# A change to a kernel

A Trainium2 kernel in Tile. Each change is traced through the code before it is run; then its result is given, and at the end why.

## The inputs

From the reference program:

~~~python
D_MODEL = 2048
BATCH = 1
SEQ = 256
DEPTH = 2
GRID_W = 64
N_MIXERS = 2
HEAD_DIM = 128
A_HEADS = 16
A_KV_HEADS = 4
ROPE_THETA = 10000.0
A_Q_BLOCK = 128
A_QKV_WIDTH = (A_HEADS + 2 * A_KV_HEADS) * HEAD_DIM
B_GROUPS = ((128, 1), (512, 4), (2048, 16))
B_HEADS_PER_GROUP = 8
B_Q_BLOCK = 64
B_WIDTH = len(B_GROUPS) * B_HEADS_PER_GROUP * HEAD_DIM
B_QKV_WIDTH = 3 * B_WIDTH
REL_BUCKETS = 32
REL_MAX_DISTANCE = 1024
D_FF = 5632
CONV_WIDTH = 3
EPS = 1e-6
NEG_INF = -1e30
N_A_LAYERS = (DEPTH + 1) // 2
N_B_LAYERS = DEPTH // 2
kernel_name = "hybrid_axial_gqa_dilated_convffn_encoder"
_drawn_inputs = setup_inputs
def setup_inputs(seed: int = 0) -> dict:
    key = jax.random.key(seed)
    ks = jax.random.split(key, 16)
    f32 = jnp.float32
    nrm = lambda k, shape, sc: jax.random.normal(k, shape, f32) * sc
    return {
        "x": jax.random.normal(ks[0], (BATCH, SEQ, D_MODEL), f32),
        "a_w_qkv": nrm(ks[1], (N_A_LAYERS, D_MODEL, A_QKV_WIDTH), D_MODEL ** -0.5),
        "a_w_o": nrm(ks[2], (N_A_LAYERS, A_HEADS * HEAD_DIM, D_MODEL), (A_HEADS * HEAD_DIM) ** -0.5),
        "a_q_gain": 1.0 + nrm(ks[3], (N_A_LAYERS, HEAD_DIM), 0.02),
        "a_k_gain": 1.0 + nrm(ks[4], (N_A_LAYERS, HEAD_DIM), 0.02),
        "b_w_qkv": nrm(ks[5], (N_B_LAYERS, D_MODEL, B_QKV_WIDTH), D_MODEL ** -0.5),
        "b_w_o": nrm(ks[6], (N_B_LAYERS, B_WIDTH, D_MODEL), B_WIDTH ** -0.5),
        "rel_bias": nrm(ks[7], (REL_BUCKETS, len(B_GROUPS) * B_HEADS_PER_GROUP), 0.5),
        "mix_norm": 1.0 + nrm(ks[8], (DEPTH, D_MODEL), 0.02),
        "ffn_norm": 1.0 + nrm(ks[9], (DEPTH, D_MODEL), 0.02),
        "w_up": nrm(ks[10], (DEPTH, D_MODEL, 2 * D_FF), D_MODEL ** -0.5),
        "conv_w": nrm(ks[11], (DEPTH, CONV_WIDTH, 2 * D_FF), CONV_WIDTH ** -0.5),
        "conv_b": nrm(ks[12], (DEPTH, 2 * D_FF), 0.01),
        "w_down": nrm(ks[13], (DEPTH, D_FF, D_MODEL), D_FF ** -0.5),
        "final_norm": 1.0 + nrm(ks[14], (D_MODEL,), 0.02),
    }
def setup_inputs(seed=0):
    import zlib
    import numpy as np
    out = dict(_drawn_inputs(seed))
    spreads = {}
    factors = {'a_q_gain': 8.0,
     'a_k_gain': 8.0,
     'mix_norm': 8.0,
     'conv_b': 5.507,
     'final_norm': 21.625,
     'ffn_norm': 4.929,
     'rel_bias': 3.565}
    for name, (base, spread) in spreads.items():
        noise = np.random.default_rng([zlib.crc32(name.encode()), seed]).standard_normal(out[name].shape)
        drawn = base * np.exp(spread * noise) if base else spread * noise
        out[name] = __import__('jax').numpy.asarray(drawn.astype(out[name].dtype))
    for name, factor in factors.items():
        out[name] = (out[name] * factor).astype(out[name].dtype)
    return out
~~~

## The kernel

This version passes the check below. Parts that the changes do not touch are left out, as marked.

~~~python
from contextlib import ExitStack
import concourse.bass as bass
import concourse.tile as tile
from concourse import mybir
from concourse._compat import with_exitstack
F32 = mybir.dt.float32
F32R = mybir.dt.float32r
AF = mybir.ActivationFunctionType
ALU = mybir.AluOpType
AX = mybir.AxisListType
P = 128
D = 2048
NT = 256
NKT = D // P
EPS = 1e-6
NPAIR = 11
NROW = 32 * NPAIR
HALVES = ((0, 6), (6, 11))
SCALE = 128.0 ** -0.5
NRAW, NHL = 4, 4
AHEAD = 60
NWARM = 11
QC = [(q, c) for q in range(4) for c in range(4)]
BY_POOL, BY_ACT, BY_DVE = QC[:7], QC[7:13], QC[13:]
@with_exitstack
def tile_encoder(ctx: ExitStack, tc: tile.TileContext, x, xT, w_a, w_ao, q_gain, k_gain, w_b, w_bo,
                 rel_bias, gains, w_up, conv, w_down, final_norm, rope, ident_c, onehot, out):
    nc = tc.nc
    PS = bass.MemoryType.PSUM
    cpool = ctx.enter_context(tc.tile_pool(name="cpool", bufs=1))
    hpool = ctx.enter_context(tc.tile_pool(name="hpool", bufs=1))
    spool = ctx.enter_context(tc.tile_pool(name="spool", bufs=1))
    small = ctx.enter_context(tc.tile_pool(name="small", bufs=2))
    accp = ctx.enter_context(tc.tile_pool(name="accp", bufs=4, space=PS))
    psp = ctx.enter_context(tc.tile_pool(name="psp", bufs=4, space=PS))
    dpool = ctx.enter_context(tc.tile_pool(name="dpool", bufs=1, space=bass.MemoryType.DRAM))
    ident = cpool.tile([P, P], F32, name="ident")
    gain = cpool.tile([P, 4, NKT], F32, name="gain")
    nhalf = cpool.tile([P, 8], F32, name="nhalf")
    act0 = cpool.tile([P, 8], F32, name="act0")
# ... lines 41 to 44 left out
    h = hpool.tile([P, 2, D], F32, name="h")
    small.tile([P, 8], F32, name="space", bufs=1)
    uid = [0]
    def nm(s):
        uid[0] += 1
        return f"{s}_{uid[0]}"
    def ps_tile():
        return psp.tile([P, 512], F32, tag="ps", name=nm("ps"))
    turn = [0]
    def copy(o, i):
        turn[0] ^= 1
        if turn[0]:
            nc.scalar.activation(o, i, AF.Copy)
        else:
            nc.vector.tensor_copy(o, i)
    pending, spare, beside = [], [], []
    def start(gen):
        if next(gen, StopIteration) is not StopIteration:
            pending.append(gen)
    def step(mid=False):
        if mid:
            beside[:] = [g for g in beside if next(g, StopIteration) is not StopIteration]
            return
        while pending:
            if next(pending[0], StopIteration) is not StopIteration:
                return
            pending.pop(0)
        if spare and next(spare[0], StopIteration) is StopIteration:
            spare.pop(0)
    def drain(keep=0):
        while len(pending) > keep or beside:
            step(True)
            if len(pending) > keep:
                step()
    extra, count = [None], [0]
    def raw_tile():
        count[0] += 1
        if extra[0] and count[0] % 3 == 0:
            pool, tags = extra[0]
            tags.append(tags.pop(0))
            return pool.tile([P, 2, 512], F32, tag=tags[0], name=nm("raw"), bufs=2 if len(tags) == 1 else 1)
        return spool.tile([P, 2, 512], F32, tag="raw", name=nm("raw"), bufs=NRAW)
    def of_m(x, m):
        return x[m] if isinstance(x, tuple) else x[:, m * P:(m + 1) * P]
    def feed(accs, lhs, kg, wap, first, last, by_m=False, pieces=1, mid=None, begun=()):
        raws, w = [], 2048 // pieces
        for i in range(max(pieces, 2)):
            if pieces < 4 or i % 2 == 0:
                raws.append(raw_tile())
            w = min(w, 1024)
            r = raws[-1].rearrange("p a c -> p (a c)")
            k = i % 2 if pieces == 4 else 0
            nc.sync.dma_start(r[:, k * w:(k + 1) * w], wap[:, i * w:(i + 1) * w])
            if mid is not None:
                mid(i)
        def mms(order):
            for m, kt in order:
                (wh, wl), j = hls[kt // 2], kt % 2
                xh, xl = lhs[4 * kg + kt][:2]
                st, sp = first and kt == 0 and m not in begun, last and kt == 3
                xh, xl = of_m(xh, m), of_m(xl, m)
                nc.tensor.matmul(accs[m], xh, wh[:, j, :], start=st, stop=False)
                nc.tensor.matmul(accs[m], xh, wl[:, j, :], start=False, stop=False)
                nc.tensor.matmul(accs[m], xl, wh[:, j, :], start=False, stop=sp)
        hls = []
        for s in range(2):
            wh = spool.tile([P, 2, 512], F32R, tag="wh", name=nm("wh"), bufs=NHL)
            wl = spool.tile([P, 2, 512], F32R, tag="wl", name=nm("wl"), bufs=NHL)
            r = raws[s]
            with tc.high_priority(offset=AHEAD):
                for i in range(max(pieces // 2, 1)):
                    c = slice(i, i + 1) if pieces == 4 else slice(0, 2)
                    nc.scalar.activation(wh[:, c], r[:, c], AF.Copy)
                    nc.vector.tensor_tensor(wl[:, c], r[:, c], wh[:, c].bitcast(F32), ALU.subtract)
            hls.append((wh, wl))
            if not by_m:
                for kt in (2 * s, 2 * s + 1):
                    mms([(m, kt) for m in range(2)])
                    step(kt % 2 == 0)
        if by_m:
            mms([(m, kt) for m in range(2) for kt in range(4)])
    def new_acc():
        return [accp.tile([P, 512], F32, tag="acc", name=nm("acc")) for _ in range(2)]
    def project(w, n, lhs, kgs, by_m=False):
        accs = new_acc()
        for i, kg in enumerate(kgs):
            end = i == len(kgs) - 1
            feed(accs, lhs, kg, w[n, kg], i == 0, end, by_m and end)
        return accs
    def fast_unit(acc, pick, wap0, wap1, begun, end, spot):
        def load(wap, i):
            r = raw_tile()
            nc.sync.dma_start(r.rearrange("p a c -> p (a c)"), wap[:, i * 1024:(i + 1) * 1024])
            return r
        b11, b21, b22, b12 = load(wap0, 0), load(wap0, 1), load(wap1, 1), load(wap1, 0)
        t1, t2, t4 = (spot(i) for i in range(3))
        sums = {3: (t1, b11, b12), 5: (b12, b12, b22), 7: (t2, t1, b22), 6: (t4, t2, b21)}
        for i, (q, r) in enumerate(((1, b11), (2, b21), (3, b22), (5, t1), (7, b12), (6, t2), (4, t4))):
            wh = spool.tile([P, 2, 512], F32R, tag="wh", name=nm("wh"), bufs=NHL)
            wl = spool.tile([P, 2, 512], F32R, tag="wl", name=nm("wl"), bufs=NHL)
            with tc.high_priority(offset=AHEAD):
                if q in sums:
                    nc.vector.tensor_tensor(*sums[q], ALU.add)
                nc.scalar.activation(wh, r, AF.Copy)
                nc.vector.tensor_tensor(wl, r, wh.bitcast(F32), ALU.subtract)
            xh, xl = pick[q]
            for j in range(2):
                st = q not in begun and j == 0
                sp = q in end and j == 1
                nc.tensor.matmul(acc[q], xh[:, j], wh[:, j], start=st, stop=False)
                nc.tensor.matmul(acc[q], xh[:, j], wl[:, j], start=False, stop=False)
                nc.tensor.matmul(acc[q], xl[:, j], wh[:, j], start=False, stop=sp)
            begun.add(q)
            step(i % 2 == 0)
    def fold(acc, n0, n1, one, two):
        def hs(m, n):
            return h[:, m, n * 512:(n + 1) * 512]
        tt = nc.vector.tensor_tensor
        a, v, w, c = one[:, 0], one[:, 1], two[:, 0], two[:, 1]
        nc.scalar.activation(a, acc[1], AF.Copy)
        yield
        tt(v, acc[6], a, ALU.subtract)
        tt(w, acc[7], v, ALU.add)
        yield
        tt(c, acc[5], v, ALU.add)
        tt(v, acc[5], w, ALU.add)
        yield
        tt(hs(0, n0), hs(0, n0), a, ALU.add)
        tt(hs(1, n0), hs(1, n0), w, ALU.subtract)
        yield
        tt(hs(0, n1), hs(0, n1), c, ALU.add)
        tt(hs(1, n1), hs(1, n1), v, ALU.add)
    def pair(wd, ns, lhs, order, spot, folds, post, hurry=0, ready=None):
        (a2, a4), (a3, a8) = new_acc(), new_acc()
        acc, begun = {2: a2, 3: a3, 4: a4, 8: a8}, set()
        sides = [a2, a4], [a3, a8]
        fasts = [kg for kg, side in order if side is None]
        added = []
        def finish(side):
            add_residual(sides[side], ns[side])
            added.append(side)
        def closing():
            yield from fold(acc, *ns, *folds())
            for side in range(2 if post else 0):
                yield
                while side not in added:
                    yield
                post(ns[side])
        for i, (kg, side) in enumerate(order):
# ... lines 194 to 221 left out
    def project_last(w, n, lhs, kgs, first_done, last_done):
        accs = new_acc()
        for i, kg in enumerate(kgs[:-2]):
            feed(accs, lhs, kg, w[n, kg], i == 0, False)
        tail = []
        for kg in kgs[-2:]:
            hls = []
            for i in range(2):
                raw = raw_tile()
                wh, wl = (spool.tile([P, 2, 512], F32R, tag=t, name=nm(t), bufs=NHL) for t in ("wh", "wl"))
# ... lines 232 to 236 left out
            tail.append((kg, hls))
        def mms(o, m, cols, kg, hls, first, last):
            for kt in range(4):
                (wh, wl), j = hls[kt // 2], kt % 2
                xh, xl = lhs[4 * kg + kt][:2]
                xh, xl = of_m(xh, m), of_m(xl, m)
                nc.tensor.matmul(o, xh, wh[:, j, cols], start=first and kt == 0, stop=False)
                nc.tensor.matmul(o, xh, wl[:, j, cols], start=False, stop=False)
                nc.tensor.matmul(o, xl, wh[:, j, cols], start=False, stop=last and kt == 3)
        for i, (kg, hls) in enumerate(tail):
# ... lines 247 to 254 left out
        last_done(accs[1], parts)
    def project2(w, n0, n1, lhs, kgs, late, first_done, hook=None, cuts=(), drained=()):
        a0, a1 = new_acc(), new_acc()
        cuts = (0, *cuts, len(kgs) - late, len(kgs))
        for c0, c1 in zip(cuts, cuts[1:]):
            part, end = range(c0, c1), c1 == len(kgs)
            if end:
                drain()
                for gen in drained:
                    start(gen())
            for accs, n in ((a0, n0), (a1, n1)):
                for i in part:
                    kg = kgs[i]
                    mid = hook and hook(n == n0, kg)
                    feed(accs, lhs, kg, w[n, kg], i == 0, i == len(kgs) - 1,
                         pieces=4 if hook and i < 2 else 2 if hook else 1, mid=mid)
                if end and n == n0:
                    first_done(a0)
        return a1
    def split_in_order(hi, lo, src):
        tc.keep_in_program_order(nc.scalar.activation(hi, src, AF.Copy))
        tc.keep_in_program_order(nc.vector.tensor_tensor(lo, src, hi.bitcast(F32), ALU.subtract))
    def split(hi, lo, src):
        if lo is None:
            copy(hi, src)
            return
        nc.scalar.activation(hi, src, AF.Copy)
        nc.vector.tensor_tensor(lo, src, hi.bitcast(F32), ALU.subtract)
    def split_scaled(hi, lo, src, sc):
        nc.scalar.activation(hi, src, AF.Copy, scale=sc)
        if lo is None:
            return
        nc.vector.scalar_tensor_tensor(lo, src, sc, hi.bitcast(F32), ALU.mult, ALU.subtract)
    def mm3(o, lhsT, rhs, ls, rs, start, stop):
        (lh, ll), (rh, rl) = lhsT, rhs
        if ll is None:
            nc.tensor.matmul(o, lh[ls], rh[rs], start=start, stop=stop)
            return
        nc.tensor.matmul(o, lh[ls], rh[rs], start=start, stop=False)
        nc.tensor.matmul(o, lh[ls], rl[rs], start=False, stop=False)
        nc.tensor.matmul(o, ll[ls], rh[rs], start=False, stop=stop)
    def pair_tile(pool, shape, tag, bufs=1, whole=False):
        if whole:
            return pool.tile(shape, F32, tag=tag + "h", name=nm(tag), bufs=bufs), None
        return tuple(pool.tile(shape, F32R, tag=tag + c, name=nm(tag + c), bufs=bufs) for c in "hl")
    def new_hT(kt):
        t = hpool.tile([P, 2 * NT], F32R, tag=f"x{kt}", name=nm("xh"))
        return t[:, :NT], t[:, NT:], t
    def pair_slot(kt, shape, dt=F32, name="pr"):
        return hpool.tile(shape, dt, tag=f"a{kt // 2}", name=nm(name))
    def new_slots(kts):
        slots = {}
        for kt in kts[::2]:
            t = slots["t", kt] = pair_slot(kt, [P, 4, NT], F32R, "a")
            for j in range(2):
                slots[kt + j] = t[:, 2 * j], t[:, 2 * j + 1]
        return slots
    def sumsq_cols(ss, n, junk):
        for m in range(2):
            nc.scalar.activation(junk(), h[:, m, n * 512:(n + 1) * 512], AF.Square,
                                 accum_out=ss[:, m, n:n + 1])
    def quad_tile(pool, tag, bufs=1):
        return pool.tile([P, 4, 8, 32], F32, tag=tag, name=nm("quad"), bufs=bufs)
    def wide_tile(pool, tag, bufs=1):
        return pool.tile([P, 8, P], F32, tag=tag, name=nm("wide"), bufs=bufs)
    def quad_T(quad, at, src):
        nc.vector.transpose(quad[:, :, at, :], src.rearrange("p (x c t) -> p c x t", c=4, t=32))
    def quad_move(o, quad, qcs=QC):
        for q, c in qcs:
            nc.gpsimd.tensor_copy(o[32 * c:32 * c + 32, :, 32 * q:32 * q + 32],
                                  quad[32 * q:32 * q + 32, c])
    def block_T(o, s, b, g):
        rows, cols = slice(32 * g, 32 * g + 32), slice(32 * b, 32 * b + 32)
        nc.vector.transpose(o[cols].rearrange("p a (m t) -> p a m t", m=2)[:, :, :, rows],
                            s[rows].rearrange("p m (a c) -> p a m c", c=P)[:, :, :, cols])
    next_space = [None]
    def quad_place(o, quad, i0, i1):
        for i in range(i0, i1):
            q, c = QC[i]
            dst, src = o[32 * c:32 * c + 32, :, 32 * q:32 * q + 32], quad[32 * q:32 * q + 32, c]
            if i % 2:
                nc.scalar.activation(dst, src, AF.Copy)
            else:
                nc.gpsimd.tensor_copy(dst, src)
    def late_transpose(hT, n, g, pool, tag, new_quad):
        def put(kt, src):
            hT[kt] = new_hT(kt)
            split_scaled(*hT[kt][:2], src, gain[:, g, kt:kt + 1])
# ... lines 343 to 375 left out
    def rsqrt_mean(dst, ss, n, eps=EPS):
        w = ss.shape[-1]
        ms = small.tile([P, w], F32, tag="ms", name=nm("ms"))
        nc.vector.tensor_scalar(ms, ss, 1.0 / n, eps, op0=ALU.mult, op1=ALU.add)
        nc.gpsimd.tensor_tensor(dst, ms, nhalf[:, :w], ALU.pow)
    warm = spool.tile([P, 2, 512], F32R, tag="wl", name="warm", bufs=NHL)
    nc.vector.memset(warm[:, 0, :].bitcast(F32), 0.0)
    wps = ps_tile()
    for _ in range(NWARM):
        nc.tensor.matmul(wps, warm[:, 0, :P], warm[:, 0, :], start=True, stop=True)
    def finish_rstd(ss):
        tot = small.tile([P, 2], F32, tag="tot", name=nm("tot"))
        nc.vector.tensor_reduce(tot, ss, axis=AX.X, op=ALU.add)
        rstd = small.tile([P, 2], F32, tag="rstd", name=nm("rstd"))
        rsqrt_mean(rstd, tot, D)
        return rstd
    def add_residual(accs, n):
        for m in range(2):
            hs = h[:, m, n * 512:(n + 1) * 512]
            nc.vector.tensor_tensor(hs, accs[m], hs, ALU.add)
    def new_ss():
        return small.tile([P, 2, 4], F32, tag="ss", name=nm("ss"))
    def junk_of(pool):
        return lambda: pool.tile([P, 512], F32, tag="junk", name=nm("junk"))
    def load_taps(l):
        cr = spool.tile([P, 3, P], F32, tag="cr", name=nm("cr"), bufs=1)
        cw = spool.tile([P, NROW], F32, tag="cw", name=nm("cw"), bufs=1)
# ... lines 403 to 405 left out
        def turn():
            yield
            t = ps_tile()
            for a in range(3):
                w = min(P, NROW - a * P)
                nc.tensor.transpose(t[:, a * P:a * P + w], cr[:w, a, :], ident[:w, :w])
            nc.vector.tensor_copy(cw, t[:, :NROW])
        return cw, turn()
    def evac_scaled(pool, accs, rstd, bufs=2):
        o = pool.tile([P, 2, 512], F32, tag="stg", name=nm("stg"), bufs=bufs)
        for m in range(2):
            nc.scalar.activation(o[:, m, :], accs[m], AF.Copy, scale=rstd[:, m:m + 1])
        return o
    def ffn(l, hT, ss_in, cw, g_next, last, side=None):
        with tc.tile_pool(name=nm("fpool"), bufs=1) as fp:
# ... lines 421 to 423 left out
            wide_tile(fp, "cv")
            fp.tile([P, 6, 2, P], F32R, tag="sx", name=nm("sx"), bufs=2)
# ... lines 426 to 428 left out
            part = small.tile([P, 2], F32, tag="part", name=nm("part"), bufs=1)
            hTn, ss = {}, new_ss()
            fins = []
            def fin(c0, c1):
                return fins[c0 // 512][:, c0 % 512:(c1 - 1) % 512 + 1]
            def load_fin():
                for n in range(4):
                    fins.append(hpool.tile([P, 512], F32, tag=f"x{n}", name=nm("fin")))
                    nc.gpsimd.dma_start(fins[n], final_norm[n * 512:(n + 1) * 512].partition_broadcast(P))
            def tap(n, j, i):
                k = 16 * n + 4 * (0, 2, 1, 3)[i] + j
                return cw[:, k:k + 1]
            def u_tile(i):
                return fp.tile([P, 4 * 2 * 129], F32, tag=f"u{i}", name=nm("u"))
            us = []
            def spot(i):
                return u_tile(i)[:, :1024].rearrange("p (a c) -> p a c", a=2)
            def folds():
                return [fp.tile([P, 2, 512], F32, tag=t, name=nm("fold")) for t in ("stg", "st")]
            def new_us():
                us[:] = [u_tile(i).rearrange("p (j m t) -> p j m t", j=4, m=2) for i in range(3)]
                for u in us:
                    nc.gpsimd.memset(u[:, :, 0, P:], 0.0)
            def halves(v):
                return v.rearrange("p (m t) -> p m t", m=2)
            def conv(blk):
# ... lines 455 to 461 left out
                for j in range(4):
# ... lines 463 to 466 left out
                    if j == 1:
                        yield
            def turned(s, u, by_act=False):
                quad = quad_tile(fp, "quad", 2)
                for m in range(2):
                    quad_T(quad, slice(m, 8, 2), s[:, m])
                for i, (q, c) in enumerate(QC):
                    o = u[32 * c:32 * c + 32, :, :, 32 * q:32 * q + 32]
                    src = quad[32 * q:32 * q + 32, c].rearrange("p (j m) t -> p j m t", m=2)
                    if i % 2 == 0 or not by_act:
                        nc.gpsimd.tensor_copy(o, src)
                    else:
                        nc.scalar.activation(o, src, AF.Copy)
            def gate_gen(accs, blk, value):
                s = evac_scaled(fp, accs, rstd, 1)
                yield
                if value is None:
                    turned(s, blk[1])
                    return
                yield from product(value)
                with tc.issue_after(value[4].pop()):
                    turned(s, blk[1])
            def product(value, eng=nc.gpsimd):
                n, u, cv, cg, made, _, _ = value
                yield from conv((n, u, cv))
                made.append(eng.tensor_tensor(cv, cg, cv, ALU.mult).ins)
            def value_gen(accs, blk, gate, last):
                s = evac_scaled(fp, accs, rstd, 1)
                yield
                turned(s, blk[1], blk[0] - NPAIR in (HALVES[0][1] - 1, NPAIR - 1))
                for _ in range(1 if last else 4):
                    yield
                yield from conv(gate)
                nc.scalar.activation(gate[2], gate[2], AF.Silu)
                if last is not None:
                    yield
                    yield from act_split(last)
            def act_split(value):
                slots, k0 = value[5:]
                cv = value[2]
                if k0 // 4 in fast:
                    slots[-1 - k0 // 4], *parts = combined(cv, k0)
                    if hf == 1:
                        plain_too(k0, 20 + 2 * fast.index(k0 // 4), *parts)
                    ready.add(k0 // 4)
                    yield
                    return
                for j in range(4):
                    hi, lo = slots[k0 + j]
                    tc.keep_in_program_order(nc.scalar.activation(hi, cv[:, j, :], AF.Copy))
                    nc.vector.tensor_tensor(lo, cv[:, j, :], hi.bitcast(F32), ALU.subtract)
                    if j == 1:
                        yield
                ready.add(k0 // 4)
            def combined(cv, k0):
                v = cv.rearrange("p (b j) (m t) -> p b j m t", b=2, m=2)
                st = fp.tile([P, 4, 2, P], F32, tag="st", name=nm("st"))
                a11, a21, a12, a22 = v[:, 0, :, 0], v[:, 0, :, 1], v[:, 1, :, 0], v[:, 1, :, 1]
                for o, x, y in ((0, a21, a22), (2, a21, a11), (1, a11, st[:, 0]), (3, a12, st[:, 1])):
                    nc.vector.tensor_tensor(st[:, o], x, y, ALU.subtract)
                own = [pair_slot(k0 + 2 * i, [P, 4, 2, P], F32R, "s") for i in range(2)]
                sx = fp.tile([P, 6, 2, P], F32R, tag="sx", name=nm("sx"), bufs=2)
                hA, lA, hB, lB = sx[:, 0:2], sx[:, 2:4], sx[:, 4], sx[:, 5]
                split_in_order(*own, st)
                split_in_order(hA, lA, v[:, :, :, 0])
                split_in_order(hB, lB, a22)
# ... lines 533 to 535 left out
                return pick, v, sx
            def plain_too(k0, spot, v, sx):
                c = pair_slot(spot, [P, 2, 2, P], F32R, "c")
                split_in_order(c[:, 0], c[:, 1], v[:, 0, :, 1])
                for kt in range(4):
                    b, j = divmod(kt, 2)
                    one = (sx[:, 4, j], sx[:, 5, j]) if b else (c[:, 0, j], c[:, 1, j])
                    slots[k0 + kt] = (sx[:, b, j], one[0]), (sx[:, 2 + b, j], one[1])
            def flush(value):
                yield
                yield from product(value, nc.vector)
                ready.add("u")
                yield
                yield
                yield from act_split(value)
            def next_u():
                us.append(us.pop(0))
                return us[0]
            kgs = list(range(4))
            ready = set()
            for hf, (p0, p1) in enumerate(HALVES):
                slots = {}
                ready.clear()
                new_us()
                fast = (1, 2)
                last_value = None
                for p in range(p0, p1):
                    k0 = 4 * (p - p0)
                    slots.update(new_slots(range(k0, k0 + 4)))
                    cg = fp.tile([P, 4, NT], F32, tag="cg", name=nm("cg"))
                    cv = fp.tile([P, 4, NT], F32, tag="cv", name=nm("cv"))
                    gate, value = (p, next_u(), cg), (NPAIR + p, next_u(), cv, cg, [], slots, k0)
                    def gate_done(accs, gate=gate, last_value=last_value):
                        start(gate_gen(accs, gate, last_value))
                    if p == 0:
                        va = project2(w_up[l], 0, NPAIR, hT, kgs, 1, gate_done)
                    else:
                        gate_done(project(w_up[l], p, hT, kgs))
                        va = project(w_up[l], NPAIR + p, hT, kgs)
                    start(value_gen(va, value, gate, last_value))
                    last_value = value
                    if p == 1 and side is not None:
                        spare.append(side())
                start(flush(last_value))
                def post(n):
                    if hf == 1 and last:
                        for m in range(2):
                            hs = h[:, m, n * 512:(n + 1) * 512]
                            nc.scalar.activation(junk(), hs, AF.Square, accum_out=ss[:, m, n:n + 1])
                            nc.gpsimd.tensor_tensor(hs, hs, fin(n * 512, (n + 1) * 512), ALU.mult)
                        if n == 2:
                            nc.vector.tensor_reduce(part, ss[:, :, :3], axis=AX.X, op=ALU.add)
                            nc.vector.tensor_scalar(part, part, 1.0 / D, EPS, op0=ALU.mult, op1=ALU.add)
                    elif hf == 1:
                        sumsq_cols(ss, n, junk)
                        start(late_transpose(hTn, n, g_next, fp, "cg", lambda: quad_tile(fp, "quad", 2)))
                def done(accs, n):
                    add_residual(accs, n)
                    post(n)
                def square_into(hs, sc):
                    nc.vector.scalar_tensor_tensor(junk()[:, :hs.shape[-1]], hs, 1.0, hs, ALU.mult, ALU.mult,
                                                   accum_out=sc)
                def root(sc, base):
                    ms = small.tile([P, 1], F32, tag="ms", name=nm("ms"))
                    nc.vector.tensor_scalar(ms, sc, 1.0 / D, base, op0=ALU.mult, op1=ALU.add)
                    r = small.tile([P, 1], F32, tag="rstd", name=nm("rstd"))
                    nc.gpsimd.tensor_tensor(r, ms, nhalf[:, :1], ALU.pow)
                    return r
                outv = out.rearrange("(p m) c -> m p c", m=2)
                def put(m, c0, c1, how, r):
                    hs = h[:, m, c0:c1]
                    if how == "fin":
                        nc.vector.scalar_tensor_tensor(hs, hs, r, fin(c0, c1), ALU.mult, ALU.mult)
                    elif how == "act":
                        nc.scalar.activation(hs, hs, AF.Copy, scale=r)
                    else:
                        nc.vector.tensor_scalar(hs, hs, r, None, op0=ALU.mult)
                def send(m, c0, c1, eng):
                    eng.dma_start(outv[m, :, c0:c1], h[:, m, c0:c1])
                def first_out(acc):
                    hs = h[:, 0, 1536:]
                    nc.vector.tensor_tensor(hs, acc, hs, ALU.add)
                    square_into(hs, ss[:, 0, 3:4])
                    r = root(ss[:, 0, 3:4], part[:, 0:1])
                    put(0, 1536, 2048, "fin", r)
                    put(0, 0, 1024, "act", r)
                    put(0, 1024, 1536, "act", r)
                    send(0, 0, 1024, nc.sync)
                    send(0, 1024, 2048, nc.sync)
                def last_out(acc, parts):
                    hs = h[:, 1, 1536:]
                    nc.vector.tensor_tensor(hs, acc, hs, ALU.add)
                    s2 = small.tile([P, 2], F32, tag="s2", name=nm("s2"), bufs=1)
# ... lines 629 to 631 left out
                    base = small.tile([P, 1], F32, tag="base", name=nm("base"), bufs=1)
                    nc.vector.tensor_scalar(base, s2[:, 0:1], 1.0 / D, part[:, 1:2], op0=ALU.mult, op1=ALU.add)
                    nc.gpsimd.tensor_tensor(ha, ha, fin(1536, 1536 + NT), ALU.mult)
                    nc.vector.tensor_tensor(hb, parts[1], hb, ALU.add)
                    square_into(hb, s2[:, 1:2])
                    r = root(s2[:, 1:2], base)
# ... lines 638 to 641 left out
                    put(1, 1024, 1536 + NT, "dve", r)
                    send(1, 1024, 1536, nc.sync)
                    put(1, 1536 + NT, 2048, "fin", r)
                    send(1, 1536, 2048, nc.sync)
                np_ = p1 - p0
                wd = w_down[l][:, p0:p1]
                extra[0] = fp, ["raw2"]
                if last and hf == 1:
                    load_fin()
                rest = [kg for kg in range(np_) if kg not in fast]
                both = {kg: [(kg, 0), (kg, 1)] for kg in rest}
                f0, f1 = ([(kg, None)] for kg in fast)
                if hf == 0:
                    for ns in (0, 1), (2, 3):
                        pair(wd, ns, slots, both[0] + both[3] + [(4, 0)] + f0 + [(4, 1), (5, 0)] + f1 + [(5, 1)], spot, folds,
                             None, 3 * (ns[0] == 0), ready)
                    continue
                accs = new_acc()
                for kg in range(np_):
                    while kg not in ready:
                        step()
                    feed(accs, slots, kg, wd[0, kg], kg == 0, kg == np_ - 1)
                    for _ in range(3):
                        if pending:
# ... lines 666 to 680 left out
        return hTn, ss
    def out_proj(w, slots, kgs, late, g_next, junk, pool, tag, new_quad, cuts=(), units=None):
        hTn, ss = {}, new_ss()
        def post(n):
            sumsq_cols(ss, n, junk)
            start(late_transpose(hTn, n, g_next, pool, tag, new_quad))
        def done(accs, n):
            add_residual(accs, n)
            post(n)
# ... lines 690 to 704 left out
        return hTn, ss
    def recombined(kg, slots, own, tmp):
        (hi0, lo0), (hi1, lo1) = ([slots["t", kt][:, o::2, :] for o in range(2)] for kt in (4 * kg, 4 * kg + 2))
        r, st = tmp(), tmp()
        for b, (hi, lo) in enumerate(((hi0, lo0), (hi1, lo1))):
# ... lines 710 to 713 left out
        a11, a21, a12, a22 = v[:, 0, :, 0], v[:, 0, :, 1], v[:, 1, :, 0], v[:, 1, :, 1]
# ... lines 715 to 719 left out
        hi, lo = own(kg)
        split_in_order(hi, lo, st)
        hi, lo = (t.rearrange("p i (j t) -> p i j t", j=2) for t in (hi, lo))
        pick = {1: (hi0[:, :, :P], lo0[:, :, :P]), 2: (hi1[:, :, :P], lo1[:, :, :P]), 4: (hi1[:, :, P:], lo1[:, :, P:])}
# ... lines 724 to 726 left out
    def evac_split(pool, accs, rstd, whole=None):
        hi, lo = pair_tile(pool, [P, 2, 512], "v") if whole is None else (whole, None)
        for m in range(2):
            split_scaled(hi[:, m, :], lo if lo is None else lo[:, m, :], accs[m], rstd[:, m:m + 1])
        return hi, lo
# ... lines 732 to 744 left out
    def heads_T_dve(o, s, pool, tag):
        hi, lo = o
        t = hi if lo is None else pool.tile([P, 4, NT], F32, tag=tag, name=nm("tT"))
        for b in range(4):
            if b:
                yield
            for g in range(4):
                block_T(t, s, b, g)
        if lo is not None:
            split(hi, lo, t)
    def mixer_a():
        with tc.tile_pool(name="apool", bufs=1) as ap:
# ... lines 757 to 759 left out
            rp = ap.tile([P, 2, 2, P], F32, tag="pTh", name="rp", bufs=4)
            gbs = ap.tile([P, 4, P], F32, tag="pTl", name="gbs", bufs=4)
            tabs = {}
            rstd = []
            def tables():
                nc.sync.dma_start(rp, rope)
                for i, (nme, g) in enumerate((("k", k_gain), ("q", q_gain))):
                    gb = gbs[:, i, :]
                    nc.sync.dma_start(gb, g.partition_broadcast(P))
                    ct = ap.tile([P, 2, P], F32, name="ct_" + nme)
                    st = ap.tile([P, 2, P], F32, name="st_" + nme)
# ... lines 771 to 778 left out
            def load_xT(n):
                xt = ap.tile([P, 4, NT], F32, tag=("qTh", "qTl", "vh", "vl")[n], name=nm("xt"))
                def load(j0, j1):
                    nc.sync.dma_start(xt[:, j0:j1, :], xT[:, 4 * n + j0:4 * n + j1, :])
                def prep(j):
                    kt = 4 * n + j
                    hT[kt] = new_hT(kt)
                    split_scaled(*hT[kt][:2], xt[:, j, :], gain[:, 0, kt:kt + 1])
# ... lines 787 to 792 left out
                def mid(i):
                    if i < 3:
                        load(i + 1, i + 2)
                    prep(i)
                return mid
            def load_x(n):
                nc.sync.dma_start(h[:, :, n * 512:(n + 1) * 512],
                                  x[:, n * 512:(n + 1) * 512].rearrange("(p m) c -> p m c", m=2))
                sumsq_cols(ss_in, n, junk)
# ... lines 802 to 815 left out
            def qk_post(accs, which, keep, scale=1.0, spread=False):
                s = evac_scaled(ap, accs, rstd[0], 1)
                ct, st = tabs[which]
                ssq = small.tile([P, 8], F32, tag="ssq", name=nm("ssq"))
                r = small.tile([P, 8], F32, tag="rqk", name=nm("rqk"), bufs=3)
                ro = ap.tile([P, 2, 512], F32, tag="ro", name=nm("ro"))
                t2 = ap.tile([P, 2, 512], F32, tag="t2", name=nm("t2"))
# ... lines 823 to 848 left out
            def k_gen(accs):
                keep = []
                yield from qk_post(accs, "k", keep)
                ro, rk = keep
                yield
                for m in range(2):
                    kv = ro[:, m, :].rearrange("p (a c) -> p a c", a=4)
                    nc.vector.tensor_tensor(kv, kv, rk[:, 4 * m:4 * m + 4, None].to_broadcast([P, 4, P]),
                                            ALU.mult)
                yield
                yield from heads_T_dve(kT, ro, ap, "t2")
# ... lines 860 to 863 left out
            def attend(g, accs):
                keep = []
                yield from qk_post(accs, "q", keep, SCALE, g > 0)
                ro, rq = keep
                rqv = rq.rearrange("p (m a) -> p m a", m=2)
                qT = pair_tile(ap, [P, 4, NT], "qT")
                yield
                beside.append(weigh(g, ro, rq, rqv, qT))
            def weigh(g, ro, rq, rqv, qT):
# ... lines 873 to 875 left out
                for i in range(4):
# ... lines 877 to 881 left out
                    mx = small.tile([P, 2], F32, tag="mx", name=nm("mx"), bufs=3)
# ... lines 883 to 888 left out
                    l = small.tile([P, 2], F32, tag="l", name=nm("l"), bufs=3)
# ... lines 890 to 919 left out
            def new_pT():
                return pair_tile(ap, [P, 4, P], "pT", 4)
            def turn_pair(i, prs):
                quad = pair_slot(16 + i, [P, 4, 8, 32], name="quad")
                for j in range(2):
                    yield
                    quad_T(quad, slice(4 * j, 4 * j + 4), prs[j].rearrange("p m c -> p (m c)"))
                return quad
            def by_transfer(g, i, prs):
                quad = yield from turn_pair(i, prs)
                there = dpool.tile([P, 4, 256], F32, tag="there", name=nm("there"), bufs=3)
# ... lines 931 to 942 left out
                def pTs():
                    for j in range(2):
                        pT = new_pT()
                        split_in_order(*(t.rearrange("p x (q t) -> p q x t", q=4) for t in pT),
                                       o[:, :, 4 * j:4 * j + 4, :])
                        yield pT
                yield from times_v(g, i, pTs())
            def by_copies(g, i, prs):
                quad = yield from turn_pair(i, prs)
                o = pair_slot(20 + i, [P, 8, P], name="wide")
                quad_move(o, quad)
                for _ in range(3):
                    yield
                def pTs():
                    for j in range(2):
                        pT = new_pT()
                        split_in_order(*pT, o[:, 4 * j:4 * j + 4])
                        yield pT
                yield from times_v(g, i, pTs())
            def by_identity(g, i, prs):
                def pTs():
                    for j in range(2):
                        t = ps_tile().rearrange("p (x c) -> p x c", c=P)
                        for m in range(2):
                            for kt in range(2):
                                nc.tensor.transpose(t[:, 2 * m + kt, :], prs[j][:, m, kt * P:(kt + 1) * P], ident)
                        pT = new_pT()
                        split(*pT, t)
                        yield pT
                yield
                yield
                yield from times_v(g, i, pTs())
            for g in range(4):
                start(attend(g, project(w_a, g, hT, kgs)))
            return *out_proj(w_ao, slots, kgs, 1, 1, junk, ap, "t2",
                             lambda: pair_slot(16, [P, 4, 8, 32], name="quad"), (2,)), cw
    scr = dpool.tile([24, 1024], F32, name="scr")
    def bias_lines():
        oc, oh, ln = (pair_slot(kt, [P, 1024], dt, t) for kt, t, dt in ((18, "oc", F32), (20, "oh", F32R), (22, "ln", F32)))
        nc.gpsimd.dma_start(oc, onehot)
        rb = small.tile([P, 24], F32, name="rb", bufs=1)
        nc.gpsimd.memset(rb, 0.0)
        nc.gpsimd.memset(rb[32:33, :], -1e30)
        nc.gpsimd.dma_start(rb[:32, :], rel_bias)
        nc.gpsimd.tensor_copy(oh, oc)
        rh, rl = (small.tile([P, 24], F32R, name=t, bufs=1) for t in ("rh", "rl"))
        nc.gpsimd.tensor_copy(rh, rb)
        nc.gpsimd.tensor_tensor(rl, rb, rh.bitcast(F32), ALU.subtract)
        for c in range(2):
            for _ in range(2):
                yield
            t = ps_tile()
            for part in (rh, rl):
                nc.tensor.matmul(t[:24, :], part, oh[:, c * 512:(c + 1) * 512], start=part is rh, stop=part is rl)
            nc.vector.tensor_copy(ln[:24, (1 - c) * 512:(2 - c) * 512][:, ::-1], t[:24, :])
        yield
        nc.gpsimd.dma_start(scr, ln[:24, :])
    def mixer_b(hT, ss_in):
        with tc.tile_pool(name="bpool", bufs=1) as bp:
# ... lines 1002 to 1008 left out
            btg = bp.tile([P, 2, 4, P], F32, tag="btg", name="btg")
            def lines(first, start, n=4):
                return bass.AP(tensor=scr.tensor, offset=scr.offset + first * 1024 + start - (P - 1),
                               ap=[[1, P], [1024, n], [1, P]])
            def biases(hf, g):
                if g == 0:
                    bt0 = [bp.tile([P, 2, 2, NT], F32, tag=f"e{n}", name=nm("bt0")) for n in range(2)]
# ... lines 1016 to 1028 left out
            for hf in range(2):
                nmx = small.tile([P, 3, 8], F32, tag="nmx", name=nm("nmx"))
                lsum = small.tile([P, 3, 8], F32, tag="lsum", name=nm("lsum"))
                nmv = nmx.rearrange("p g (m a) -> p g m a", m=2)
                probs = []
                e = small.tile([P, 3, 8], F32, tag="e", name=nm("e"))
                def k_gen(accs, kT):
                    ks = evac_scaled(bp, accs, rstd)
                    yield
                    yield
                    yield from heads_T_dve(kT, ks, bp, "vl")
                def s_gen(g, accs, kT, bts, nmx=nmx, lsum=lsum, nmv=nmv, probs=probs, e=e):
# ... lines 1041 to 1045 left out
                    W = NT if g == 0 else P
                    for i in range(4):
# ... lines 1048 to 1053 left out
                        lg = bp.tile([P, 2, NT], F32, tag="lg", name=nm("lg"), bufs=2)
# ... lines 1055 to 1075 left out
                    mn = small.tile([P, 8], F32, tag="mn", name=nm("mn"))
# ... lines 1077 to 1086 left out
                def value_stage(hf=hf, probs=probs, e=e, vs=vs):
                    turned, pTs, outs = {}, {}, {}
                    def turn_heads(quad, n, heads, first):
                        for i in heads:
                            if n < 2:
# ... lines 1092 to 1102 left out
                    def place(quad, n):
                        o = wide_tile(bp, ("kTh", "kTl", "qTh", "qTl")[n])
                        if hf == 1 and n > 1:
                            quad_place(o, quad, 0, 16)
                        else:
                            quad_move(o, quad)
                        if n < 2:
                            for i in range(2):
                                turned[0, 2 * n + i] = o[:, 4 * i:4 * i + 4].rearrange("p x c -> p (x c)")
                        else:
                            for i in range(4):
                                turned[n - 1, i] = o[:, 2 * i:2 * i + 2].rearrange("p x c -> p (x c)")
                    def new_quad():
                        return quad_tile(bp, "stg", 2)
                    def round_head(i):
                        both = bp.tile([P, 2, 2 * NT], F32R, tag="pT", name=nm("pT"), bufs=2)
                        pTs[i] = hi, lo = both[:, 0], both[:, 1]
                        src = turned.pop((0, i))
                        tc.keep_in_program_order(nc.scalar.activation(hi, src, AF.Copy))
                        nc.vector.tensor_tensor(lo, src, hi.bitcast(F32), ALU.subtract)
# ... lines 1123 to 1177 left out
                v12 = [bp.tile([P, 2, 512], F32, tag=f"e{n}", name=nm("v12")) for n in range(2)]
                for g in range(3):
                    accs = project(w_b, 6 * g + 4 + hf, hT, kgs)
                    vs[g] = evac_split(bp, accs, rstd, v12[g - 1] if g else None)
                    if g == 0:
                        start(value_stage())
            def own(kg):
                return pair_tile(bp, [P, 4, NT], "qT" if kg else "kT")
            def tmp():
                return bp.tile([P, 4, NT], F32, tag="pT", name=nm("tmp"), bufs=2)
            def spot(i):
                t = ("vh", 1) if i == 0 else ("pT", 2)
                return bp.tile([P, 2, 512], F32, tag=t[0], name=nm("sum"), bufs=t[1])
            def folds():
                return [bp.tile([P, 2, 512], F32, tag=t, name=nm("fold")) for t in ("btg", "vh")]
            return *out_proj(w_bo, slots, [0, 2, 4, 1, 3, 5], 3, 3, junk, bp, "vl", lambda: quad_tile(bp, "stg", 2),
                             (), ((0, 2), own, tmp, spot, folds, (bp, ["e0", "e1"]))), cw
    hT, ss, cw = mixer_a()
    hT, ss = ffn(0, hT, ss, cw, 2, False, bias_lines)
    hT, ss, cw = mixer_b(hT, ss)
    ffn(1, hT, ss, cw, None, True)
def _bucket(rel):
    import numpy as np
    nb, exact = 16, 8
    n = np.abs(rel)
    nf = np.maximum(n, 1).astype(np.float32)
    big = exact + (np.log(nf / np.float32(exact)) / np.float32(np.log(1024 / exact))
                   * np.float32(nb - exact)).astype(np.int32)
    big = np.minimum(big, nb - 1)
    return np.where(rel > 0, nb, 0) + np.where(n < exact, n, big)
# ... lines 1208 to 1218 left out
    oh = np.zeros((P, 1024), np.float32)
# ... lines 1220 to 1227 left out
    return rope, np.eye(P, dtype=np.float32), oh
def _pack(w):
    k, n = w.shape
    return w.reshape(k // 512, 4, P, n // 512, 512).transpose(3, 0, 2, 1, 4).reshape(n // 512, k // 512, P, 2048)
def kernel(**inputs):
# ... lines 1233 to 1237 left out
    rope, eye, oh = _constants()
# ... lines 1239 to 1263 left out
    for name, v in ins:
        v = np.ascontiguousarray(v)
        arrays[f"in_{name}_dram"] = v
        args.append(nc.dram_tensor(f"in_{name}_dram", v.shape, mybir.dt.from_np(v.dtype), kind="ExternalInput").ap())
    args.append(nc.dram_tensor("out_0_dram", (NT, D), F32, kind="ExternalOutput").ap())
# ... lines 1269 to 1273 left out
~~~

## The check

Each version is built for the chip and then run in the instruction-level simulator with its race detector on. The run must end, and the outputs must be finite and agree with the reference within bounds. A version can fail by a data race, a semaphore race, a deadlock, NaN or inf, wrong values, a read of memory that it has not written, or a refusal by the build. The simulator fills memory that was never written with NaN and refuses most reads of bytes that still belong to an earlier tile. Tile gives a tile its slot at its first write; tiles of one tag take their slots in the order in which the code first writes them, while other ready work may be reordered; a deadlock over slots is found when the kernel is built.

## Change 1, to the kernel above

~~~diff
--- before.py
+++ after.py
@@ -1,4 +1,5 @@
 from contextlib import ExitStack
+from functools import partial
 import concourse.bass as bass
 import concourse.tile as tile
 from concourse import mybir
@@ -19,6 +20,8 @@
 SCALE = 128.0 ** -0.5
 NRAW, NHL = 4, 4
 AHEAD = 60
+UP = 1, 4, 6, 7, 10
+UP_ORDER = (1, 0), (2, 0), (3, 0), (1, 1), (0, None), (2, 1), (3, 1)
 NWARM = 11
 QC = [(q, c) for q in range(4) for c in range(4)]
 BY_POOL, BY_ACT, BY_DVE = QC[:7], QC[7:13], QC[13:]
@@ -137,7 +140,7 @@
             nc.sync.dma_start(r.rearrange("p a c -> p (a c)"), wap[:, i * 1024:(i + 1) * 1024])
             return r
         b11, b21, b22, b12 = load(wap0, 0), load(wap0, 1), load(wap1, 1), load(wap1, 0)
-        t1, t2, t4 = (spot(i) for i in range(3))
+        t1, t2, t4 = (b11, b22, b21) if spot is None else (spot(i) for i in range(3))
         sums = {3: (t1, b11, b12), 5: (b12, b12, b22), 7: (t2, t1, b22), 6: (t4, t2, b21)}
         for i, (q, r) in enumerate(((1, b11), (2, b21), (3, b22), (5, t1), (7, b12), (6, t2), (4, t4))):
             wh = spool.tile([P, 2, 512], F32R, tag="wh", name=nm("wh"), bufs=NHL)
@@ -151,9 +154,10 @@
             for j in range(2):
                 st = q not in begun and j == 0
                 sp = q in end and j == 1
-                nc.tensor.matmul(acc[q], xh[:, j], wh[:, j], start=st, stop=False)
-                nc.tensor.matmul(acc[q], xh[:, j], wl[:, j], start=False, stop=False)
-                nc.tensor.matmul(acc[q], xl[:, j], wh[:, j], start=False, stop=sp)
+                a, b = (x[j] if isinstance(x, tuple) else x[:, j] for x in (xh, xl))
+                nc.tensor.matmul(acc[q], a, wh[:, j], start=st, stop=False)
+                nc.tensor.matmul(acc[q], a, wl[:, j], start=False, stop=False)
+                nc.tensor.matmul(acc[q], b, wh[:, j], start=False, stop=sp)
             begun.add(q)
             step(i % 2 == 0)
     def fold(acc, n0, n1, one, two):
@@ -511,6 +515,7 @@
                     ready.add(k0 // 4)
                     yield
                     return
+                slots.update(new_slots(range(k0, k0 + 4)))
                 for j in range(4):
                     hi, lo = slots[k0 + j]
                     tc.keep_in_program_order(nc.scalar.activation(hi, cv[:, j, :], AF.Copy))
@@ -551,8 +556,63 @@
             def next_u():
                 us.append(us.pop(0))
                 return us[0]
+            picks = {}
+            def sums(kg, at, r, st):
+                hts = [hT[4 * kg + j][:2] for j in range(4)]
+                for j, (hi, lo) in enumerate(hts):
+                    nc.vector.tensor_tensor(r[:, j], hi.bitcast(F32), lo.bitcast(F32), ALU.add)
+                    if j == 1:
+                        yield
+                v = r.rearrange("p (b j) (m t) -> p b j m t", b=2, m=2)
+                st = st.rearrange("p i (j t) -> p i j t", j=2)
+                a11, a21, a12, a22 = v[:, 0, :, 0], v[:, 0, :, 1], v[:, 1, :, 0], v[:, 1, :, 1]
+                yield
+                for o, x, y in ((0, a21, a22), (2, a21, a11), (1, a11, st[:, 0]), (3, a12, st[:, 1])):
+                    nc.vector.tensor_tensor(st[:, o], x, y, ALU.subtract)
+                yield
+                own = [pair_slot(at + 2 * i, [P, 4, 2, P], F32R, "s") for i in range(2)]
+                split_in_order(*own, st)
+                pick = {q: tuple(tuple(hts[b + j][i][:, m * P:(m + 1) * P] for j in range(2)) for i in range(2))
+                        for q, b, m in ((1, 0, 0), (2, 2, 0), (4, 2, 1))}
+                for q, i in ((5, 0), (6, 1), (7, 2), (3, 3)):
+                    pick[q] = own[0][:, i], own[1][:, i]
+                picks[kg] = pick
+            def up_pair(p, order, gate_done):
+                (a2, a4), (a3, a8) = new_acc(), new_acc()
+                acc, begun = {2: a2, 3: a3, 4: a4, 8: a8}, set()
+                sides, ns = ((a2, a4), (a3, a8)), (p, NPAIR + p)
+                tt = nc.vector.tensor_tensor
+                for i, (kg, side) in enumerate(order):
+                    later = {s for _, s in order[i + 1:]}
+                    if side is None:
+                        acc.update({q: ps_tile() for q in (1, 5, 6, 7)})
+                        end = [q for q, s in ((1, None), (5, None), (6, None), (7, None), (2, 0), (4, 0), (3, 1))
+                               if not later & {None, s}]
+                        fast_unit(acc, picks[kg], *(w_up[l][n, kg] for n in ns), begun, end, None)
+                    else:
+                        mine = ((2, 4), (3, 8))[side]
+                        feed(sides[side], hT, kg, w_up[l][ns[side], kg], not begun.issuperset(mine),
+                             not later & {side, None}, begun=[m for m in range(2) if mine[m] in begun])
+                        begun.update(mine)
+                    if 0 in begun or not begun >= {1, 2} or later & {0, None}:
+                        continue
+                    begun.add(0)
+                    a, t = junk(), fp.tile([P, 2, 512], F32, tag="st", name=nm("fold"))
+                    v, w = t[:, 0], t[:, 1]
+                    nc.scalar.activation(a, acc[1], AF.Copy)
+                    tt(v, acc[6], a, ALU.subtract)
+                    tt(w, acc[7], v, ALU.add)
+                    tt(a2, a2, a, ALU.add)
+                    tt(a4, a4, w, ALU.subtract)
+                    gate_done((a2, a4))
+                    tt(v, acc[5], v, ALU.add)
+                    tt(w, acc[5], w, ALU.add)
+                tt(a3, a3, v, ALU.add)
+                tt(a8, a8, w, ALU.add)
+                return a3, a8
             kgs = list(range(4))
             ready = set()
+            extra[0] = fp, ["raw2"]
             for hf, (p0, p1) in enumerate(HALVES):
                 slots = {}
                 ready.clear()
@@ -561,14 +621,18 @@
                 last_value = None
                 for p in range(p0, p1):
                     k0 = 4 * (p - p0)
-                    slots.update(new_slots(range(k0, k0 + 4)))
                     cg = fp.tile([P, 4, NT], F32, tag="cg", name=nm("cg"))
                     cv = fp.tile([P, 4, NT], F32, tag="cv", name=nm("cv"))
                     gate, value = (p, next_u(), cg), (NPAIR + p, next_u(), cv, cg, [], slots, k0)
                     def gate_done(accs, gate=gate, last_value=last_value):
                         start(gate_gen(accs, gate, last_value))
+                    first = partial(sums, 0, (20, 16)[hf], cg, cv)
+                    if p == p0 and hf == 1:
+                        start(first())
                     if p == 0:
-                        va = project2(w_up[l], 0, NPAIR, hT, kgs, 1, gate_done)
+                        va = project2(w_up[l], 0, NPAIR, hT, kgs, 1, gate_done, None, (), [first])
+                    elif p in UP:
+                        va = up_pair(p, UP_ORDER, gate_done)
                     else:
                         gate_done(project(w_up[l], p, hT, kgs))
                         va = project(w_up[l], NPAIR + p, hT, kgs)
@@ -645,7 +709,6 @@
                     send(1, 1536, 2048, nc.sync)
                 np_ = p1 - p0
                 wd = w_down[l][:, p0:p1]
-                extra[0] = fp, ["raw2"]
                 if last and hf == 1:
                     load_fin()
                 rest = [kg for kg in range(np_) if kg not in fast]
~~~

### Trace

1. The diff in order.
 - Hunks 1-2 import `partial` and add `UP = 1, 4, 6, 7, 10` and `UP_ORDER`.
 - `fast_unit` with `spot is None` reuses raw tiles b11, b22, b21 for the sums (tags "raw", "raw2").
 - Its matmuls take `x[j]` from tuples.
 - `act_split` now calls `new_slots` itself (hpool tags a0, a1 and a6 to a11).
 - New `sums` writes cg, cv and two `pair_slot(at + 2*i)` tiles, and fills `picks`.
 - New `up_pair` uses four acc tiles, four ps tiles, junk and "st".
 - `extra[0]` is set before the halves (tag "raw2").
 - The p loop drops `new_slots`, starts `first`, and routes p in UP to `up_pair`.
 - The later `extra[0]` line goes.

2. Raw aliasing in `fast_unit`. Is a value overwritten before its use? q=1 reads b11 and q=2 reads b21. At q=3, `t1=b11` becomes b11+b12, while wh/wl still come from b22. At q=5, b12 += b22, and r=t1. At q=7, `t2=b22` becomes t1+b22, after q=3 has read b22; r is b12. At q=6, b21 becomes t2+b21, after q=2; r is t2. At q=4, r is t4=b21. Every overwrite follows its last use, and Tile orders the WAR pairs. Four raws are live at once: "raw" has 4 slots, and every third goes to "raw2" with 2. This closes.

3. Start and stop flags for UP_ORDER. (1,0) starts acc 2 and 4; (2,0) and (3,0) find both begun. (1,1) starts 3 and 8. At (0,None), q = 1, 5, 6, 7 start while 2, 3, 4 continue. `later` is {1}, so `end` holds 1, 5, 6, 7, 2, 4 and leaves out 3. (3,1) has empty `later`, so it stops 3 and 8. Each acc is [P,512] F32, one 2 KiB bank, so no start clears another group's bits. Closed.

4. Fold in `up_pair`. Are the DVE operands legal? `tt(v, acc[6], a)`, `tt(a2, a2, a)` and `tt(a4, a4, w)` each take one PSUM input beside an SBUF tile and write fp32. The Trainium skill's PSUM page allows one PSUM tensor input per VectorE instruction and 4-byte writes. a2 and a4 are written after the last matmul into them, and `gate_done` evacuates them through a traced dependency. t ("st") has its last reads before the return. This is legal.

5. Is `picks[0]` set before p=1 looks it up? In `project2`, `late`=1 and `drained=[first]`: after `drain()`, `start(first())` runs to the first yield (kt 0 and 1 summed). Each `feed` makes two pending steps. a0's feed takes it to the second and third yields, and the first pending step of a1's feed runs `own`, the split and `picks[kg] = pick`. The temporaries cg and cv of p=0 are next written by conv, in `value_gen` and `product`, queued behind `first` in `pending`. The key exists and the temporaries are free.

6. Same question at p=6. If a closing fold is still queued, it has at most four nexts left. `first` ends by about step 6. UP_ORDER makes 8 pending steps before `(0, None)`. The lines of `pair` are partly left out; nothing printed contradicts this. The slots at 16 and 18 are last read by p=10's fast unit, and p=10's own `new_slots(16..19)` is now taken in `act_split` from `flush`, later. Second-half `plain_too` spots are 20 and 22, disjoint from these. Second half closes.

7. First half: `(20, 16)[hf]` gives at=20. `own` is `pair_slot(20)` and `pair_slot(22)`, that is hpool tags a10 and a11, one slot each. First written at p=0. Readers are `pick[5], pick[6], pick[7], pick[3]` in the fast units of p=1 and p=4. Who else first-writes a10 or a11 between p=0 and p=4? `new_slots(20..23)` belongs to p=5's `act_split`, after p=4. However, `ffn(0, ..., bias_lines)` passes a `side`, and at p==1 `spare.append(side())` queues it. `bias_lines` takes `(18, "oc")`, `(20, "oh")`, `(22, "ln")`: tags a9, a10, a11. Two of three coincide with `own`.

8. When does `bias_lines` run? `step` reaches `spare` only with `pending` empty. On the printed yields, a `value_gen` with a last value needs about 5 nexts after its start and a `gate_gen` about 2, about 7 per p. p=2 and p=3 go through `project` and give 16 pending steps each, and p=4 gives 8 more before its fast unit. Part of `conv` is left out, but 40 steps against about 20 nexts leaves a wide margin. `bias_lines` needs six nexts: setup with `nc.gpsimd.tensor_copy(oh, oc)`, a bare yield, ps matmul and the `ln` copy, bare yield, second matmul, and the store. They fall within p=2 and p=3, before p=4's fast unit is written.

9. Could the scheduler get round this by running p=4's matmuls first? `oh` gets the a10 slot only after `own[0]` is released, and release depends on all its readers, including p=4's `nc.tensor.matmul(acc[q], a, wh[:, j])` with `pick[5]`. That matmul writes `acc[5]`, a `ps_tile()` of tag "ps" created at p=4. The bias matmul writes `t = ps_tile()`, same tag, written earlier in the code, and reads `oh`. Tiles of one tag are first written in code order, so `acc[5]` cannot take its slot before t does. t waits for `oh`, `oh` for `own[0]`, `own[0]` for the matmul into `acc[5]`, which waits for t. The cycle is closed.

10. Could four ps slots break it? No: the tag order holds whatever the number of free slots, since t's first write itself awaits `oh`. `ln` on a11 repeats the conflict with `own[1]`, read by the same p=4 unit (`xl`). Nothing refreshes `picks[0]` between p=1 and p=4, so the old tiles are really needed.

11. Weighing: flags, aliasing, PSUM operands and the second half hold. The first-half slots 20 and 22 are kept alive to p=4 across `bias_lines`, which claims the same single-slot tags at p=2. This holds on every schedule, and Tile would see it as a slot wait that never clears. The forecast is a deadlock found when the kernel is built.

Verdict before the run: it deadlocks (chance of passing: 5 in 100).

### Result

The version deadlocked.

~~~text
DeadlockException: Deadlock detected!
Tile oh_708_3537 (needed by I-3544, InstTensorCopy from kernel.py::1050) is waiting for a slot of tag 'a10' of pool 'hpool' (bufs=1); all of that tag's slots are held by s_606_2951.
Tile wh_864_4428 (needed by I-4430, InstActivation from kernel.py::151) is waiting for a slot of tag 'wh' of pool 'spool' (bufs=4); all of that tag's slots are held by wh_852_4364, wh_858_4395, wh_860_4406, wh_862_4417.
Tile raw_887_4563 (needed by I-4564, InstDMACopy from kernel.py::100) is waiting for a slot of tag 'raw' of pool 'spool' (bufs=4); all of that tag's slots are held by raw_849_4358, raw_869_4450, raw_870_4452, raw_876_4496.
Tile raw_900_4667 (needed by I-4668, InstDMACopy from kernel.py::100) is waiting for a slot of tag 'raw2' of pool 'fpool_535' (bufs=2); all of that tag's slots are held by raw_875_4494, raw_888_4565.
If the tiles on a line above must be live at the same time, raise bufs= for their tag or give some of them another tag.
  line 1332, in kernel: with _tile.TileContext(nc) as tc:
~~~

## Trying a fix

Step 7 found it: `oh` waits for `a10`, held by `s_606_2951`, which is `own[0]` from `(20, 16)[hf]`; the `wh`, `raw` and `raw2` lines follow from step 9's cycle. First-half `own` needs two tags free until p=4 and outside `bias_lines`: `a6`, `a7`.

~~~diff
--- before.py
+++ after.py
@@ -627,5 +627,5 @@
                     def gate_done(accs, gate=gate, last_value=last_value):
                         start(gate_gen(accs, gate, last_value))
-                    first = partial(sums, 0, (20, 16)[hf], cg, cv)
+                    first = partial(sums, 0, (12, 16)[hf], cg, cv)
                     if p == p0 and hf == 1:
                         start(first())
~~~

`own` moves to `a6` and `a7`. Their next writer is p=3's `act_split`, run by the `value_gen` started after p=4's `up_pair`, so the last fast unit reading `own` is already written. Earlier mixer users precede `drain()`. `bias_lines` keeps `a9` to `a11`, and tile sizes are unchanged. The remaining risk is a second fault behind the deadlock, for instance in the second half or around the "st" tile; nothing printed shows one. Chance of passing: 82 in 100.

The patched version passed the check.

The run confirms that `own` on a6 and a7 lets the build finish and the outputs agree; the patched version was not run on a chip. It says nothing of step 9's return path link by link. The patch cures the fault and keeps the whole change. In exchange, p=3's `new_slots(12..15)` tiles now wait for p=4's fast unit to finish reading `own`. The sentence "Earlier mixer users precede `drain()`" rests partly on left-out lines of the mixers; the pass shows only that no such use deadlocked the build or spoiled a result. Another place to mend, not run, is the line `if p == 1 and side is not None:`: queuing `side()` after p=4 would put the first writes of `oh` and `ln` behind the last reader of `own` in the code.

## Why change 1 failed

Tile's rules decide it: a tag with one slot passes to the next tile only after the last reader of the tile that holds it, and tiles of one tag are first written in code order.

Before the change, no tile on a10 or a11 had to live from p=0 to p=4: the first half first wrote those tags in `act_split` for p=5, behind `bias_lines` in the code.

On a chip. The build stops while the instructions are being ordered, so no program exists and nothing reaches a chip.

The trace in hindsight. Steps 7 to 9 decided it, and their counts hold: p=2 and p=3 give 16 pending steps each, p=4 gives 8 before its fast unit, 40 in all, and `bias_lines` needs six nexts.

The message confirms a10. The a11 conflict of step 10 is not named in it, but follows from the code. Step 8's margin rested partly on the left-out part of `conv`; the reported wait for `oh` bears out its conclusion. Step 6 rested partly on left-out lines of `pair`; the patched version keeps that code and passed.

To carry over. When a change makes a tile live across later loop trips, list every tile that needs a slot of the same tag in between, including those of generators queued in `spare`. Where the slots do not suffice, check whether any reader of the old tile waits, by data, by a kept order or by any shared tag, for work that needs the new tile; if one does, the wait is a cycle.
